# A change to a kernel

A Trainium2 kernel in Tile for eight cores. Each change is traced through the code before it is run; then its result is given, and at the end why.

## The inputs

From the reference program:

~~~python
D_MODEL = 1024
BATCH = 1
SEQ = 512
DEPTH = 1
DEC_BATCH = 1
DEC_SEQ = 2048
PAST_LEN = 128
N_Q_HEADS = 8
N_KV_HEADS = 2
HEAD_DIM = 64
WINDOW = 128
ATTN_BLOCK = 128
GLA_HEADS = 4
GLA_HEAD_K = 64
GLA_HEAD_V = 128
GLA_GATE_RANK = 16
GLA_GATE_NORMALIZER = 16.0
GLA_CHUNK = 16
N_EXPERTS = 16
EXPERT_HIDDEN = 1024
CAPACITY_FACTOR = 2
NORM_EPS = 1e-6
ATTN_Q_WIDTH = N_Q_HEADS * HEAD_DIM
ATTN_KV_WIDTH = N_KV_HEADS * HEAD_DIM
GLA_KEY_WIDTH = GLA_HEADS * GLA_HEAD_K
GLA_VAL_WIDTH = GLA_HEADS * GLA_HEAD_V
IN_SPLITS = (ATTN_Q_WIDTH, ATTN_KV_WIDTH, ATTN_KV_WIDTH, GLA_KEY_WIDTH, GLA_KEY_WIDTH,
             GLA_VAL_WIDTH, GLA_VAL_WIDTH, GLA_GATE_RANK, GLA_GATE_RANK, D_MODEL, D_MODEL)
IN_WIDTH = (ATTN_Q_WIDTH + 2 * ATTN_KV_WIDTH + 2 * GLA_KEY_WIDTH + 2 * GLA_VAL_WIDTH
            + 2 * GLA_GATE_RANK + 2 * D_MODEL)
kernel_name = 'hybrid_swa_gla_ec_encoder'
~~~

The reference program's inputs, by name, type and shape, before any split over the cores:

~~~text
x_prompt: bfloat16 [1, 512, 1024]
x_sample: bfloat16 [1, 2048, 1024]
c_prompt: bfloat16 [1, 1024]
c_sample: bfloat16 [1, 1024]
w_ada: bfloat16 [1, 1024, 6144]
b_ada: bfloat16 [1, 6144]
norm_pre_mix: bfloat16 [1, 1024]
norm_post_mix: bfloat16 [1, 1024]
w_in: bfloat16 [1, 1024, 4384]
attn_sink: bfloat16 [1, 8]
gla_wa2_fwd: bfloat16 [1, 16, 256]
gla_ba_fwd: bfloat16 [1, 256]
gla_wa2_bwd: bfloat16 [1, 16, 256]
gla_ba_bwd: bfloat16 [1, 256]
gla_norm: bfloat16 [1, 128]
w_branch_attn: bfloat16 [1, 512, 1024]
w_branch_gla: bfloat16 [1, 512, 1024]
w_out: bfloat16 [1, 1024, 1024]
norm_pre_ffn: bfloat16 [1, 1024]
norm_post_ffn: bfloat16 [1, 1024]
w_router: bfloat16 [1, 1024, 16]
w_gate_e: bfloat16 [1, 16, 1024, 1024]
w_up_e: bfloat16 [1, 16, 1024, 1024]
w_down_e: bfloat16 [1, 16, 1024, 1024]
~~~

## The kernel

This version passes the check below. Parts that the changes do not touch are left out, as marked.

~~~python
import numpy as np
import concourse.bass as bass
from concourse import mybir
from concourse.kernels.custom_comms import mesh
G8 = [list(range(8))]
MESH = ("core_a", "core_b", "hbm")
f32, f16, bf = mybir.dt.float32, mybir.dt.float16, mybir.dt.bfloat16
u16, u32 = mybir.dt.uint16, mybir.dt.uint32
ACT = mybir.ActivationFunctionType
ALU = mybir.AluOpType
AX = mybir.AxisListType
EPS = 1e-6
NEG = -60000.0
def input_shard_spec():
    return {
        "x_prompt": (None, MESH, None),
        "x_sample": (None, MESH, None),
        "w_ada": (None, None, MESH),
        "b_ada": (None, MESH),
        "w_gate_e": (None, MESH, None, None),
        "w_up_e": (None, MESH, None, None),
        "w_down_e": (None, MESH, None, None),
    }
def kernel(tc, ins, outs):
    nc = tc.nc
    V, S, P, T, SY = nc.vector, nc.scalar, nc.gpsimd, nc.tensor, nc.sync
# ... lines 27 to 32 left out
    tab_s = np.stack([np.where(ds_ <= 128, -s * ds_, NEG) for s in slopes], 1)
    tab_p = np.stack([np.where(dp_ <= 128, -s * dp_, NEG) for s in slopes], 1)
    edge = np.zeros((8, 832), np.float32)
    for c in range(8):
        ps_ = np.arange(512) + 256 * c - 128
        edge[c, :512] = np.where((ps_ >= 0) & (ps_ < 2048), 0, NEG)
        pp_ = np.arange(320) + 64 * c - 128
        edge[c, 512:] = np.where((pp_ >= 0) & (pp_ < 512), 0, NEG)
    onehot = np.zeros((8, 128, 16), np.float32)
    for c in range(8):
        onehot[c, :64, 2 * c] = 1
        onehot[c, 64:, 2 * c + 1] = 1
    mseg = np.ones((128, 4, 320), np.float32)
    mseg[:, :, 0] = 0
    mseg[:, :, 256] = 0
    isb = (np.arange(128) >= 64).astype(np.float32)
    iw = np.arange(128) % 64
    cols = np.zeros((128, 32), np.float32)
# ... lines 51 to 57 left out
    NPASS = 4
    for k in range(NPASS):
        cols[:, 8 + k] = iw * 128.0 / 64.0 ** (k + 1)
    for j in range(4):
        cols[:, 16 + j] = iw + 64 * j
    sel2 = np.zeros((2, 128), np.float32)
    sel2[0, :64] = 1
    sel2[1, 64:] = 1
    blk = (isb[:, None] == isb[None, :]).astype(np.float32)
    t_i = np.arange(128)
    mf = np.broadcast_to((t_i[:, None] <= t_i[None, :])[:, None, :], (128, 4, 128)).astype(np.float32)
    def table(name, arr):
        dt = np.float16 if name in ("tb_bs", "tb_bp", "tb_edge", "tb_eye16") else np.float32
        return nc.inline_tensor(np.ascontiguousarray(arr.astype(dt)), name=name)
    tb = {n: table("tb_" + n, a) for n, a in dict(
        bs=tab_s.reshape(128, -1), bp=np.concatenate([tab_p, 0 * tab_p]).reshape(128, -1), edge=edge, oh=onehot.reshape(8 * 128, 16),
        mseg=mseg.reshape(128, -1), cols=cols, sel2=sel2, blk=blk, mf=mf.reshape(128, -1),
        eye=np.eye(128), eye16=np.eye(128)).items()}
    pid_s = SY.partition_id()
    from contextlib import ExitStack
    es = ExitStack()
    with es:
# ... lines 80 to 82 left out
        drp = es.enter_context(tc.tile_pool(name="drp", bufs=1, space=bass.MemoryType.DRAM))
        nps = [0]
        def ps(shape=(128, 512), dt=f32):
            nps[0] += 1
            return psp.tile(list(shape), dt, name=f"ps{nps[0]}", tag="ps", bufs=8)
        def ct(name, shape, dt=f32):
            return cst.tile(list(shape), dt, name=name)
        def mm(o, l, r, start=True, stop=True):
            T.matmul(o, l, r, start=start, stop=stop)
        x_sb = ct("x_sb", [128, 3, 1024], bf)
# ... lines 93 to 97 left out
        eye32 = ct("eye32", [128, 128])
        S.dma_start(eye32[:], tb["eye"][:])
        colt = ct("colt", [128, 32])
# ... lines 101 to 107 left out
        def wt(name, shape, off, dt=bf):
            return wreg.tile(shape, dt, name=name, offset=off)
# ... lines 110 to 127 left out
        eye16 = ct("eye16", [128, 128], f16)
# ... lines 129 to 131 left out
        wr32 = ct("wr32", [128, 8, 16])
        P.dma_start(wr32[:], ins["w_router"][0].rearrange("(k p) e -> p k e", p=128))
        oh = ct("oh", [128, 16])
        SY.dma_start(oh[:], tb["oh"][bass.ds(pid_s * 128, 128), :])
        ed = ct("ed", [1, 832], f16)
        SY.dma_start(ed[:], tb["edge"][bass.ds(pid_s, 1), :])
        zer = ct("zer", [128, 1024], bf)
        V.memset(zer[:], 0.0)
        x1 = ct("x1", [128, 3, 1024], f32)
        st = ct("st", [128, 48], f32)
        PT = [128, 128, 64]
        C0 = [0, 128, 256]
        mx = ExitStack()
        act = mx.enter_context(tc.sbuf_pool(name="act", bufs=1))
        def at(name, shape, dt=f32, tag=None, bufs=1):
            return act.tile(list(shape), dt, name=name, tag=tag or name, bufs=bufs)
        th = at("th", [128, 2, 8])
# ... lines 149 to 174 left out
        mod = ct("mod", [128, 6, 8, 2])
        def vbc(i):
            return vec[:, 8 * i:8 * i + 8].unsqueeze(2).to_broadcast([128, 8, 2])
        V.scalar_tensor_tensor(mod[:, 0], av[:, 1], 1.0, vbc(0), ALU.add, ALU.mult)
# ... lines 179 to 181 left out
        V.tensor_copy(mod[:, 4], av[:, 3])
        V.tensor_tensor(mod[:, 5], av[:, 5], vbc(3), ALU.mult)
        xh = at("xh", [128, 3, 1024], f32)
        for t in range(3):
            n = PT[t]
            jk = at("jk", [128, 1024], bf)
            S.activation(jk[0:n], x_sb[0:n, t, :], ACT.Square, accum_out=st[0:n, t:t + 1])
            V.tensor_scalar(st[0:n, 4 + t:5 + t], st[0:n, t:t + 1], 1.0 / 1024, EPS, ALU.mult, ALU.add)
            P.tensor_tensor(st[0:n, 8 + t:9 + t], st[0:n, 4 + t:5 + t], colt[0:n, 5:6], ALU.pow)
            V.tensor_scalar(xh[0:n, t, :], x_sb[0:n, t, :], st[0:n, 8 + t:9 + t], None, ALU.mult)
        hT = at("hT", [128, 8, 320], f16)
        pts = [ps() for _ in range(4)]
        ptp = ps()
        for t in range(2):
            for f in range(8):
                o = pts[f // 2][:, (f % 2) * 256 + t * 128:(f % 2) * 256 + t * 128 + 128]
                T.transpose(o, xh[:, t, 128 * f:128 * f + 128], eye32[:])
        for f in range(8):
            T.transpose(ptp[:, 64 * f:64 * f + 64], xh[0:64, 2, 128 * f:128 * f + 128], eye32[0:64, 0:64])
# ... lines 201 to 210 left out
        prow = ps()
        T.transpose(prow[0:64, 0:128], mcp[:], eye32[:])
        rows = at("rows", [64, 128])
        V.tensor_copy(rows[:], prow[0:64, 0:128])
        rowd = drp.tile([64, 128], f32, name="rowd")
        S.dma_start(rowd[:], rows[:])
        def projT(lhs_fn, n=128):
            p = ps()
            for k in range(8):
                mm(p[0:n, 0:320], lhs_fn(k), hT[:, k, :], k == 0, k == 7)
            return p
        def projN(w, t, c0, c1):
            p = ps()
            for k in range(8):
                mm(p[0:PT[t], 0:c1 - c0], hT[:, k, C0[t]:C0[t] + PT[t]], w[:, k, c0:c1], k == 0, k == 7)
            return p
# ... lines 227 to 235 left out
        P.memset(evk[:, 10:12, :], 0.0)
        mesh.tile_mesh_allgather_device(tc, evk[:, 2:10, :], kvm[:], "R p f -> S p R f", replica_groups=G8)
        glT = at("glT", [65, 320], f16)
        V.memset(glT[64:65, :], 1.0)
# ... lines 240 to 243 left out
        for d, (nm, r0) in enumerate((("fwd", 0), ("bwd", 32))):
# ... lines 245 to 285 left out
        V.scalar_tensor_tensor(ro[:], Gt[:, :, 128:129], colt[:, 2:3], ro[:], ALU.mult, ALU.add)
        def bc(a, n):
            return a.to_broadcast([128, 4, n])
        xs_ = at("xst", [128, 4, 320], tag="g3")
# ... lines 290 to 294 left out
        kst = at("kst", [128, 3, 4, 128], f16)
# ... lines 296 to 312 left out
        rcv = at("rcv", [128, 8, 132], f16)
# ... lines 314 to 340 left out
        X = at("X", [128, 4, 320], tag="g2")
        for t, rc in enumerate((63, 191, 287)):
# ... lines 343 to 363 left out
        F, B = slice(0, 64), slice(64, 128)
# ... lines 365 to 369 left out
        bs = wt("bs", [128, 8, 384], 0, f16)
        S.dma_start(bs[:].rearrange("p h k -> p (h k)"), tb["bs"][:])
        bp = wt("bp", [128, 8, 320], 6144, f16)
# ... lines 373 to 391 left out
        atT = at("atT", [128, 4, 320], f16)
        sm = at("sm", [128, 3, 5, 8])
        for t in range(3):
# ... lines 395 to 413 left out
            for h in range(8):
# ... lines 415 to 425 left out
                for b in range(nb):
                    vv = vblk[t + b] if t < 2 else vwp[:, b, :]
                    mm(po[64 * g:64 * g + 64, j, 0:n], vv[:, 64 * g:64 * g + 64], PTs[0:bl, b, 0:n], b == 0, b == nb - 1)
            V.tensor_copy(atT[:, :, C0[t]:C0[t] + n], po[:, :, 0:n])
        grs = at("grs", [128, 4, 320], tag="g2")
        for h in range(4):
# ... lines 432 to 448 left out
        w_o = wt("w_o", [128, 8, 1024], 36864)
        SY.dma_start(w_o[:], ins["w_out"][0].rearrange("(k p) n -> p k n", p=128))
        rd = rowd[:].rearrange("(s v f) p -> s (v f p)", s=2, v=4)
        growS = wt("growS", [128, 3, 1024], 0, f32)
        growP = wt("growP", [64, 3, 1024], 53248, f32)
        rd = rowd[:].rearrange("(s v f) p -> s (v f p)", s=2, v=4)
        SY.dma_start(growS[:].rearrange("p v d -> p (v d)"), rd[0:1, 0:3072].to_broadcast([128, 3072]))
        SY.dma_start(growP[:].rearrange("p v d -> p (v d)"), rd[1:2, 0:3072].to_broadcast([64, 3072]))
# ... lines 457 to 463 left out
        for o, sl_ in ((AoF, F), (AoB, B)):
# ... lines 465 to 498 left out
        mT = at("mT", [128, 8, 320], f16, tag="hT")
        for f in range(8):
# ... lines 501 to 510 left out
            V.scalar_tensor_tensor(m2[:], tgg[f // 4][:, f % 4, :], 1.0, p[:, 0:320], ALU.add, ALU.mult)
            P.tensor_tensor(mT[:, f, :], m1[:], m2[:], ALU.add)
        h2 = at("h2", [128, 3, 1024], f32, tag="xh")
        hs = at("hs", [128, 3, 1024], f16, tag="hs6")
        h2T = [at(f"h2T{i}", [128, 4, 320], tag=tg_) for i, tg_ in enumerate(("g0", "g4"))]
        h2S = drp.tile([8, 256, 1024], f16, name="h2S")
        h2P = drp.tile([8, 64, 1024], f16, name="h2P")
        lg = at("lg", [128, 3, 16])
        V.memset(lg[64:128, 2, :], 0.0)
        for t in range(3):
            n = PT[t]
            grow = growS if t < 2 else growP
            pp = [ps(), ps()]
            for c in range(2):
                for k in range(8):
                    mm(pp[c][0:n, :], mT[:, k, C0[t]:C0[t] + n], w_o[:, k, 512 * c:512 * c + 512], k == 0, k == 7)
            for c in range(2):
                jk = at("jk", [128, 512], bf)
                S.activation(jk[0:n], pp[c][0:n, :], ACT.Square, accum_out=st[0:n, 12 + 2 * t + c:13 + 2 * t + c])
            sb = st[0:n, 18 + t:19 + t]
            V.tensor_tensor(sb, st[0:n, 12 + 2 * t:13 + 2 * t], st[0:n, 13 + 2 * t:14 + 2 * t], ALU.add)
            V.tensor_scalar(sb, sb, 0.25 / 1024, EPS, ALU.mult, ALU.add)
            rb = st[0:n, 21 + t:22 + t]
            P.tensor_tensor(rb, sb, colt[0:n, 5:6], ALU.pow)
            V.tensor_scalar(rb, rb, 0.5, None, ALU.mult)
            for c in range(2):
                cs = slice(512 * c, 512 * c + 512)
                V.scalar_tensor_tensor(x1[0:n, t, cs], pp[c][0:n, :], rb, grow[0:n, 0, cs], ALU.mult, ALU.mult)
            P.tensor_tensor(x1[0:n, t, :], x1[0:n, t, :], x_sb[0:n, t, :], ALU.add)
            jk = at("jk", [128, 1024], bf)
            S.activation(jk[0:n], x1[0:n, t, :], ACT.Square, accum_out=st[0:n, 24 + t:25 + t])
            sc = st[0:n, 27 + t:28 + t]
# ... lines 543 to 545 left out
            V.scalar_tensor_tensor(h2[0:n, t, :], x1[0:n, t, :], rc, grow[0:n, 1, :], ALU.mult, ALU.mult)
            V.tensor_tensor(h2[0:n, t, :], h2[0:n, t, :], grow[0:n, 2, :], ALU.add)
            S.copy(hs[0:n, t, :], h2[0:n, t, :])
            for f in range(0, 8, 4):
                p = ps((128, 4, 128))
                for i in range(4):
                    T.transpose(p[:, i, 0:n], h2[0:n, t, 128 * (f + i):128 * (f + i) + 128], eye32[0:n, 0:n])
                (V.tensor_copy if f else S.copy)(h2T[f // 4][:, :, C0[t]:C0[t] + n], p[:, :, 0:n])
            p = ps()
            for k in range(8):
                mm(p[0:n, 0:16], h2T[k // 4][:, k % 4, C0[t]:C0[t] + n], wr32[:, k, :], k == 0, k == 7)
            V.tensor_copy(lg[0:n, t, :], p[0:n, 0:16])
# ... lines 558 to 560 left out
        ex = at("ex", [128, 3, 16])
        S.activation(ex[:], lg[:], ACT.Exp)
        lsum = at("lsum", [128, 3, 1])
# ... lines 564 to 567 left out
        V.reciprocal(lsum[:], lsum[:])
        V.tensor_tensor(ex[:], ex[:], lsum[:].to_broadcast([128, 3, 16]), ALU.mult)
# ... lines 570 to 574 left out
        v2 = drp.tile([2, 8, 320], f32, name="v2")
        mesh.tile_mesh_alltoall_device(tc, v2[:], laT[:], "R (S e) t -> S e R t", replica_groups=G8)
        afS = drp.tile([8, 2, 128, 16], f32, name="afS")
        afP = drp.tile([8, 64, 16], f32, name="afP")
        for t in range(2):
            mesh.tile_mesh_allgather_device(tc, afS[:, t], ex[:, t, :], "R p e -> S R p e", replica_groups=G8)
        mesh.tile_mesh_allgather_device(tc, afP[:], ex[0:64, 2, :], "R p e -> S R p e", replica_groups=G8)
# ... lines 582 to 586 left out
        W = {}
        for e in range(2):
            for i, nm in enumerate(("w_gate_e", "w_up_e")):
                w = wt(f"{nm}{e}", [128, 8, 1024], 16384 * (2 * e + i))
                SY.dma_start(w[:], ins[nm][0][e].rearrange("(k p) n -> p k n", p=128))
                W[e, i] = w
        yS = drp.tile([2048, 1024], bf, name="yS")
        yP = drp.tile([512, 1024], bf, name="yP")
        for i in range(8):
            SY.dma_start(yS[256 * i:256 * i + 256, :].rearrange("(p r) d -> p r d", r=2), zer[:].unsqueeze(1).to_broadcast([128, 2, 1024]))
        for i in range(2):
            SY.dma_start(yP[256 * i:256 * i + 256, :].rearrange("(p r) d -> p r d", r=2), zer[:].unsqueeze(1).to_broadcast([128, 2, 1024]))
        mo = es.enter_context(tc.sbuf_pool(name="mo", bufs=1, reuse_waits="tile"))
        def mt(name, shape, dt=f32, tag=None, bufs=1):
            return mo.tile(list(shape), dt, name=name, tag=tag or name, bufs=bufs)
        for e in range(2):
# ... lines 603 to 605 left out
        vS = mt("vS", [128, 2048])
        vP = mt("vP", [128, 512])
        for e in range(2):
            (SY, S)[e].dma_start(vS[64 * e:64 * e + 64, :].rearrange("p (r q) -> p r q", r=8),
                                 v2[e:e + 1, :, 0:256].to_broadcast([64, 8, 256]))
            (SY, S)[e].dma_start(vP[64 * e:64 * e + 64, :].rearrange("p (r q) -> p r q", r=8),
                                 v2[e:e + 1, :, 256:320].to_broadcast([64, 8, 64]))
        jS = mt("jS", [128, 2048], bf)
        jP = mt("jP", [128, 512], bf)
        lo = mt("lo", [128, 2])
        lom = mt("lom", [128, 2])
        thr = mt("thr", [128, 2])
        cnt = mt("cnt", [128, 2])
        ind = mt("ind", [128, 2], bf)
        V.memset(lo[:], -128.0)
        V.tensor_scalar(thr[:], lo[:], colt[:, 8:9], None, ALU.add)
        for k in range(NPASS):
            w = 128.0 / 64.0 ** (k + 1)
            V.tensor_scalar(lom[:], lo[:], -w, None, ALU.add)
            V.tensor_scalar(jS[:], vS[:], thr[:, 0:1], None, ALU.is_ge, ALU.add, accum_out=cnt[:, 0:1])
            V.tensor_scalar(jP[:], vP[:], thr[:, 1:2], None, ALU.is_ge, ALU.add, accum_out=cnt[:, 1:2])
            V.tensor_tensor(ind[:], cnt[:], colt[:, 6:8], ALU.is_ge)
            p = ps()
            mm(p[:, 0:2], blkb[:], ind[:])
            V.scalar_tensor_tensor(lo[:], p[:, 0:2], w, lom[:], ALU.mult, ALU.add)
            if k + 1 < NPASS:
                V.tensor_scalar(thr[:], lo[:], colt[:, 9 + k:10 + k], None, ALU.add)
        mS = mt("mS", [128, 2048], f16)
        mP = mt("mP", [128, 512], f16)
        cS = mt("cS", [128, 2048], f16)
        cP = mt("cP", [128, 512], f16)
        V.tensor_scalar(mP[:], vP[:], lo[:, 1:2], None, ALU.is_ge)
        V.tensor_tensor_scan(cP[:], mP[:], mP[:], 0.0, ALU.add, ALU.max)
        V.tensor_scalar(mS[:], vS[:], lo[:, 0:1], None, ALU.is_ge)
        V.tensor_tensor_scan(cS[:], mS[:], mS[:], 0.0, ALU.add, ALU.max)
        idf = mt("idf", [128, 5])
        jc = mt("jc", [128, 2048], f16, tag="jS")
        V.tensor_scalar(jc[:, 0:512], cP[:], colt[:, 16:17], None, ALU.is_le, ALU.add, accum_out=idf[:, 4:5])
        for j in range(4):
            V.tensor_scalar(jc[:], cS[:], colt[:, 16 + j:17 + j], None, ALU.is_le, ALU.add, accum_out=idf[:, j:j + 1])
        idu = mt("idu", [128, 5], u32)
        V.tensor_copy(idu[:], idf[:])
        order = [4, 0, 1, 2, 3]
        xg = {}
        gt_ = mt("gt_", [128, 5, 16])
        for j in order:
            srcx = h2P[:].rearrange("r p d -> (r p) d") if j == 4 else h2S[:].rearrange("r p d -> (r p) d")
            srca = afP[:].rearrange("r p e -> (r p) e") if j == 4 else afS[:].rearrange("r t p e -> (r t p) e")
            xg[j] = mt(f"xg{j}", [128, 1024], f16)
            P.indirect_dma_start(out=xg[j][:], out_offset=None, in_=srcx,
                                 in_offset=bass.IndirectOffsetOnAxis(ap=idu[:, j:j + 1], axis=0))
            P.indirect_dma_start(out=gt_[:, j, :], out_offset=None, in_=srca,
                                 in_offset=bass.IndirectOffsetOnAxis(ap=idu[:, j:j + 1], axis=0))
        ig = mt("ig", [128, 2, 5])
        V.tensor_copy(ig[:, 0, :], idf[:])
        V.tensor_tensor(gt_[:], gt_[:], oh[:].unsqueeze(1).to_broadcast([128, 5, 16]), ALU.mult)
        V.tensor_reduce(ig[:, 1, :].unsqueeze(2), gt_[:], AX.X, ALU.add)
        ie, ge = {}, {}
        for e in range(2):
            p = ps((128, 2, 3))
            mm(p[0:64, :, :], eye32[:, 64 * e:64 * e + 64], ig[:, :, 0:5:2])
            mm(p[64:128, :, 0:2], eye32[:, 64 * e:64 * e + 64], ig[:, :, 1:4:2])
            gg = mt(f"gg{e}", [128, 3])
            ii = mt(f"ii{e}", [128, 3], u32)
            V.tensor_copy(gg[0:64], p[0:64, 1, :])
            V.tensor_copy(gg[64:128, 0:2], p[64:128, 1, 0:2])
            V.tensor_copy(ii[0:64], p[0:64, 0, :])
            V.tensor_copy(ii[64:128, 0:2], p[64:128, 0, 0:2])
            ie[e], ge[e] = ii, gg
        xT = [mt(f"xT{e}", [128, 8, 320], f16) for e in range(2)]
        for n_, j in enumerate(order):
            for half in range(2):
                p = ps((128, 4, 128), f16)
                for i in range(4):
                    f = 4 * half + i
                    T.transpose(p[:, i, :], xg[j][:, 128 * f:128 * f + 128], eye16[:])
                for e in range(2):
                    (V.tensor_copy if e else S.copy)(
                        xT[e][:, 4 * half:4 * half + 4, 64 * j:64 * j + 64], p[:, :, 64 * e:64 * e + 64])
# ... lines 685 to 712 left out
        g2S = mt("g2S", [128, 1024], f32, tag="mS")
        g2P = mt("g2P", [64, 1024], f32, tag="cS")
        SY.dma_start(g2S[:], rd[0:1, 3072:4096].to_broadcast([128, 1024]))
        SY.dma_start(g2P[:], rd[1:2, 3072:4096].to_broadcast([64, 1024]))
        eyeb = mt("eyeb", [128, 128], bf)
        V.tensor_copy(eyeb[:], eye32[:])
# ... lines 719 to 750 left out
~~~

## The check

Each version is built for the chip and then run in the instruction-level simulator with its race detector on. The run must end, and the outputs must be finite and agree with the reference within bounds. A version can fail by a data race, a semaphore race, a deadlock, NaN or inf, wrong values, a read of memory that it has not written, or a refusal by the build. The simulator fills memory that was never written with NaN and refuses most reads of bytes that still belong to an earlier tile. Tile gives a tile its slot at its first write; tiles of one tag take their slots in the order in which the code first writes them, while other ready work may be reordered; a deadlock over slots is found when the kernel is built.

## Change 1, to the kernel above

~~~diff
--- before.py
+++ after.py
@@ -38,10 +38,6 @@
         edge[c, :512] = np.where((ps_ >= 0) & (ps_ < 2048), 0, NEG)
         pp_ = np.arange(320) + 64 * c - 128
         edge[c, 512:] = np.where((pp_ >= 0) & (pp_ < 512), 0, NEG)
-    onehot = np.zeros((8, 128, 16), np.float32)
-    for c in range(8):
-        onehot[c, :64, 2 * c] = 1
-        onehot[c, 64:, 2 * c + 1] = 1
     mseg = np.ones((128, 4, 320), np.float32)
     mseg[:, :, 0] = 0
     mseg[:, :, 256] = 0
@@ -60,18 +56,26 @@
         cols[:, 8 + k] = iw * 128.0 / 64.0 ** (k + 1)
     for j in range(4):
         cols[:, 16 + j] = iw + 64 * j
-    sel2 = np.zeros((2, 128), np.float32)
-    sel2[0, :64] = 1
-    sel2[1, 64:] = 1
+    itab = np.full((128, 2, 320), -1e5, np.float32)
+    for e in range(2):
+        itab[64 * e:64 * e + 64, e, 0:256] = np.arange(256)
+        itab[64 * e:64 * e + 64, e, 256:320] = np.arange(64)
+    tri = ((isb[:, None] == isb[None, :]) & (iw[:, None] < iw[None, :])).astype(np.float32)
+    i32 = np.broadcast_to(np.arange(32)[None, :], (128, 32))
+    cols[:, 20] = 32 * iw
+    cols[:, 21] = 8 * iw
+    cols[:, 22], cols[:, 23] = np.arange(128), np.arange(128) + 128
+    NA = 896
+    cols[:, 6], cols[:, 7] = 256 - NA / 2, 64 - 512 / 2
     blk = (isb[:, None] == isb[None, :]).astype(np.float32)
     t_i = np.arange(128)
     mf = np.broadcast_to((t_i[:, None] <= t_i[None, :])[:, None, :], (128, 4, 128)).astype(np.float32)
     def table(name, arr):
-        dt = np.float16 if name in ("tb_bs", "tb_bp", "tb_edge", "tb_eye16") else np.float32
+        dt = np.float16 if name in ("tb_bs", "tb_bp", "tb_edge", "tb_eye16", "tb_itab") else np.float32
         return nc.inline_tensor(np.ascontiguousarray(arr.astype(dt)), name=name)
     tb = {n: table("tb_" + n, a) for n, a in dict(
-        bs=tab_s.reshape(128, -1), bp=np.concatenate([tab_p, 0 * tab_p]).reshape(128, -1), edge=edge, oh=onehot.reshape(8 * 128, 16),
-        mseg=mseg.reshape(128, -1), cols=cols, sel2=sel2, blk=blk, mf=mf.reshape(128, -1),
+        bs=tab_s.reshape(128, -1), bp=np.concatenate([tab_p, 0 * tab_p]).reshape(128, -1), edge=edge,
+        mseg=mseg.reshape(128, -1), cols=cols, itab=itab.reshape(128, -1), tri=tri, i32=i32, blk=blk, mf=mf.reshape(128, -1),
         eye=np.eye(128), eye16=np.eye(128)).items()}
     pid_s = SY.partition_id()
     from contextlib import ExitStack
@@ -131,12 +135,14 @@
         P.dma_start(blkb[:], tb["blk"][:])
         wr32 = ct("wr32", [128, 8, 16])
         P.dma_start(wr32[:], ins["w_router"][0].rearrange("(k p) e -> p k e", p=128))
-        oh = ct("oh", [128, 16])
-        SY.dma_start(oh[:], tb["oh"][bass.ds(pid_s * 128, 128), :])
+        eyeb = ct("eyeb", [128, 128], bf)
+        P.dma_start(eyeb[:], tb["eye"][:])
+        trit = ct("trit", [128, 128])
+        S.dma_start(trit[:], tb["tri"][:])
+        i32t = ct("i32t", [128, 32])
+        S.dma_start(i32t[:], tb["i32"][:])
         ed = ct("ed", [1, 832], f16)
         SY.dma_start(ed[:], tb["edge"][bass.ds(pid_s, 1), :])
-        zer = ct("zer", [128, 1024], bf)
-        V.memset(zer[:], 0.0)
         x1 = ct("x1", [128, 3, 1024], f32)
         st = ct("st", [128, 48], f32)
         PT = [128, 128, 64]
@@ -145,6 +151,8 @@
         act = mx.enter_context(tc.sbuf_pool(name="act", bufs=1))
         def at(name, shape, dt=f32, tag=None, bufs=1):
             return act.tile(list(shape), dt, name=name, tag=tag or name, bufs=bufs)
+        wo_my = at("wo_my", [128, 1024], bf, tag="rcv")
+        SY.dma_start(wo_my[:], ins["w_out"][0][bass.ds(pid_s * 128, 128), :])
         th = at("th", [128, 2, 8])
         S.activation(th[:], cT[:], ACT.Tanh, scale=0.5)
         sl = at("sl", [128, 2, 8])
@@ -181,23 +189,25 @@
         V.scalar_tensor_tensor(mod[:, 3], av[:, 4], 1.0, vbc(2), ALU.add, ALU.mult)
         V.tensor_copy(mod[:, 4], av[:, 3])
         V.tensor_tensor(mod[:, 5], av[:, 5], vbc(3), ALU.mult)
-        xh = at("xh", [128, 3, 1024], f32)
+        dg = at("dg", [128, 3, 2, 128], bf, tag="kst")
         for t in range(3):
             n = PT[t]
             jk = at("jk", [128, 1024], bf)
             S.activation(jk[0:n], x_sb[0:n, t, :], ACT.Square, accum_out=st[0:n, t:t + 1])
             V.tensor_scalar(st[0:n, 4 + t:5 + t], st[0:n, t:t + 1], 1.0 / 1024, EPS, ALU.mult, ALU.add)
-            P.tensor_tensor(st[0:n, 8 + t:9 + t], st[0:n, 4 + t:5 + t], colt[0:n, 5:6], ALU.pow)
-            V.tensor_scalar(xh[0:n, t, :], x_sb[0:n, t, :], st[0:n, 8 + t:9 + t], None, ALU.mult)
+            r_ = st[0:n, 8 + t:9 + t]
+            P.tensor_tensor(r_, st[0:n, 4 + t:5 + t], colt[0:n, 5:6], ALU.pow)
+            V.tensor_scalar(dg[0:n, t, 0, 0:n], eyeb[0:n, 0:n], r_, None, ALU.mult)
+            V.scalar_tensor_tensor(dg[0:n, t, 1, 0:n], eyeb[0:n, 0:n], r_, dg[0:n, t, 0, 0:n], ALU.mult, ALU.subtract)
         hT = at("hT", [128, 8, 320], f16)
         pts = [ps() for _ in range(4)]
         ptp = ps()
-        for t in range(2):
+        for t in range(3):
+            n = PT[t]
             for f in range(8):
-                o = pts[f // 2][:, (f % 2) * 256 + t * 128:(f % 2) * 256 + t * 128 + 128]
-                T.transpose(o, xh[:, t, 128 * f:128 * f + 128], eye32[:])
-        for f in range(8):
-            T.transpose(ptp[:, 64 * f:64 * f + 64], xh[0:64, 2, 128 * f:128 * f + 128], eye32[0:64, 0:64])
+                o = pts[f // 2][:, (f % 2) * 256 + t * 128:(f % 2) * 256 + t * 128 + 128] if t < 2 else ptp[:, 64 * f:64 * f + 64]
+                for hl in range(2):
+                    mm(o, x_sb[0:n, t, 128 * f:128 * f + 128], dg[0:n, t, hl, 0:n], hl == 0, hl == 1)
         for f in range(8):
             src = pts[f // 2][:, (f % 2) * 256:(f % 2) * 256 + 256]
             if f % 2:
@@ -210,10 +220,63 @@
         P.tensor_copy(mcp[:].rearrange("p (s v f) -> p v f s", s=2, v=4), mod[:, 2:6])
         prow = ps()
         T.transpose(prow[0:64, 0:128], mcp[:], eye32[:])
-        rows = at("rows", [64, 128])
+        rows = at("rows", [64, 128], f16)
         V.tensor_copy(rows[:], prow[0:64, 0:128])
-        rowd = drp.tile([64, 128], f32, name="rowd")
+        rowd = drp.tile([64, 128], f16, name="rowd")
         S.dma_start(rowd[:], rows[:])
+        xT_ = at("xTr", [128, 8, 320], bf, tag="g4")
+        for f in range(0, 8, 2):
+            p = ps((128, 2, 320), bf)
+            for i in range(2):
+                for t in range(3):
+                    T.transpose(p[:, i, C0[t]:C0[t] + PT[t]], x_sb[0:PT[t], t, 128 * (f + i):128 * (f + i) + 128],
+                                eyeb[0:PT[t], 0:PT[t]])
+            S.copy(xT_[:, f:f + 2, :], p[:])
+        wa = at("wa", [128, 8, 2, 16], tag="k16")
+        wq = at("wq", [128, 8, 2, 16], tag="qo16")
+        wsum = at("wsum", [128, 8, 2, 16], tag="atT")
+        wa16 = at("wa16", [128, 8, 2, 2, 16], f16)
+        wq16 = at("wq16", [128, 8, 2, 2, 16], f16)
+        wrb = wr32[:].unsqueeze(2).to_broadcast([128, 8, 2, 16])
+        def mb(i):
+            return mod[:, i].unsqueeze(3).to_broadcast([128, 8, 2, 16])
+        P.tensor_tensor(wa[:], wrb, mb(3), ALU.mult)
+        P.tensor_tensor(wq[:], wa[:], mb(2), ALU.mult)
+        P.tensor_tensor(wsum[:], wrb, mb(4), ALU.mult)
+        for w_, h_ in ((wa, wa16), (wq, wq16)):
+            P.tensor_copy(h_[:, :, :, 0, :], w_[:])
+            P.tensor_tensor(h_[:, :, :, 1, :], w_[:], h_[:, :, :, 0, :], ALU.subtract)
+        ws2 = at("ws2", [128, 32])
+        V.tensor_reduce(ws2[:].unsqueeze(2), wsum[:].rearrange("p k s e -> p (s e) k"), AX.X, ALU.add)
+        on32 = at("on32", [128, 128], tag="m2")
+        P.memset(on32[:], 1.0)
+        p = ps()
+        mm(p[:, 0:32], on32[:], ws2[:])
+        c0 = at("c0", [128, 2, 16])
+        V.tensor_copy(c0[:].rearrange("p s e -> p (s e)"), p[:, 0:32])
+        woT = at("woT", [128, 8, 128], bf, tag="rs")
+        p = ps((128, 8, 128), bf)
+        for k in range(8):
+            T.transpose(p[:, k, :], wo_my[:, 128 * k:128 * k + 128], eyeb[:])
+        S.copy(woT[:], p[:])
+        p = ps((128, 2, 2, 16))
+        for k in range(8):
+            mm(p[:], woT[:, k, :], wq16[:, k], k == 0, k == 7)
+        m2f = at("m2f", [128, 2, 16])
+        V.tensor_copy(m2f[:], p[:, :, 0, :])
+        V.tensor_tensor(m2f[:], m2f[:], p[:, :, 1, :], ALU.add)
+        m2h = at("m2h", [128, 2, 2, 16], f16)
+        V.tensor_copy(m2h[:, :, 0, :], m2f[:])
+        V.tensor_tensor(m2h[:, :, 1, :], m2f[:], m2h[:, :, 0, :], ALU.subtract)
+        M2 = at("M2", [128, 8, 64], f16)
+        lgx = at("lgx", [128, 3, 16])
+        for t in range(3):
+            n, s_ = PT[t], 0 if t < 2 else 1
+            p = ps((128, 2, 16))
+            for k in range(8):
+                mm(p[0:n], xT_[:, k, C0[t]:C0[t] + n], wa16[:, k, s_], k == 0, k == 7)
+            V.tensor_copy(lgx[0:n, t, :], p[0:n, 0, :])
+            V.tensor_tensor(lgx[0:n, t, :], lgx[0:n, t, :], p[0:n, 1, :], ALU.add)
         def projT(lhs_fn, n=128):
             p = ps()
             for k in range(8):
@@ -235,6 +298,8 @@
         P.memset(evk[:, 0:2, :], 0.0)
         P.memset(evk[:, 10:12, :], 0.0)
         mesh.tile_mesh_allgather_device(tc, evk[:, 2:10, :], kvm[:], "R p f -> S p R f", replica_groups=G8)
+        mesh.tile_mesh_allgather_device(tc, M2[:], m2h[:].rearrange("p s h e -> p (s h e)"), "R p f -> S p R f",
+                                        replica_groups=G8)
         glT = at("glT", [65, 320], f16)
         V.memset(glT[64:65, :], 1.0)
         p = projT(lambda k: wgl[:, k, :], 64)
@@ -427,6 +492,14 @@
                     vv = vblk[t + b] if t < 2 else vwp[:, b, :]
                     mm(po[64 * g:64 * g + 64, j, 0:n], vv[:, 64 * g:64 * g + 64], PTs[0:bl, b, 0:n], b == 0, b == nb - 1)
             V.tensor_copy(atT[:, :, C0[t]:C0[t] + n], po[:, :, 0:n])
+        zer = at("zer", [128, 1024], bf, tag="kst")
+        P.memset(zer[:], 0.0)
+        yS = drp.tile([2048, 1024], bf, name="yS")
+        yP = drp.tile([512, 1024], bf, name="yP")
+        for i in range(8):
+            SY.dma_start(yS[256 * i:256 * i + 256, :].rearrange("(p r) d -> p r d", r=2), zer[:].unsqueeze(1).to_broadcast([128, 2, 1024]))
+        for i in range(2):
+            SY.dma_start(yP[256 * i:256 * i + 256, :].rearrange("(p r) d -> p r d", r=2), zer[:].unsqueeze(1).to_broadcast([128, 2, 1024]))
         grs = at("grs", [128, 4, 320], tag="g2")
         for h in range(4):
             p = projT(lambda k: w_r[:, k, 128 * h:128 * h + 128])
@@ -449,8 +522,8 @@
         w_o = wt("w_o", [128, 8, 1024], 36864)
         SY.dma_start(w_o[:], ins["w_out"][0].rearrange("(k p) n -> p k n", p=128))
         rd = rowd[:].rearrange("(s v f) p -> s (v f p)", s=2, v=4)
-        growS = wt("growS", [128, 3, 1024], 0, f32)
-        growP = wt("growP", [64, 3, 1024], 53248, f32)
+        growS = wt("growS", [128, 3, 1024], 0, f16)
+        growP = wt("growP", [64, 3, 1024], 6144, f16)
         rd = rowd[:].rearrange("(s v f) p -> s (v f p)", s=2, v=4)
         SY.dma_start(growS[:].rearrange("p v d -> p (v d)"), rd[0:1, 0:3072].to_broadcast([128, 3072]))
         SY.dma_start(growP[:].rearrange("p v d -> p (v d)"), rd[1:2, 0:3072].to_broadcast([64, 3072]))
@@ -510,51 +583,57 @@
             m2 = at("m2", [128, 320], f32)
             V.scalar_tensor_tensor(m2[:], tgg[f // 4][:, f % 4, :], 1.0, p[:, 0:320], ALU.add, ALU.mult)
             P.tensor_tensor(mT[:, f, :], m1[:], m2[:], ALU.add)
-        h2 = at("h2", [128, 3, 1024], f32, tag="xh")
         hs = at("hs", [128, 3, 1024], f16, tag="hs6")
-        h2T = [at(f"h2T{i}", [128, 4, 320], tag=tg_) for i, tg_ in enumerate(("g0", "g4"))]
         h2S = drp.tile([8, 256, 1024], f16, name="h2S")
         h2P = drp.tile([8, 64, 1024], f16, name="h2P")
         lg = at("lg", [128, 3, 16])
         V.memset(lg[64:128, 2, :], 0.0)
+        plg = ps((128, 3, 2, 16))
+        for t in range(3):
+            n, s_ = PT[t], 0 if t < 2 else 1
+            for k in range(8):
+                mm(plg[0:n, t], mT[:, k, C0[t]:C0[t] + n], M2[:, k, 32 * s_:32 * s_ + 32], k == 0, k == 7)
+        lgm = at("lgm", [128, 3, 16])
         for t in range(3):
             n = PT[t]
-            grow = growS if t < 2 else growP
-            pp = [ps(), ps()]
+            V.tensor_copy(lgm[0:n, t], plg[0:n, t, 0, :])
+            V.tensor_tensor(lgm[0:n, t], lgm[0:n, t], plg[0:n, t, 1, :], ALU.add)
+        po_ = {}
+        for t in range(3):
+            n = PT[t]
+            po_[t] = [ps(), ps()]
             for c in range(2):
                 for k in range(8):
-                    mm(pp[c][0:n, :], mT[:, k, C0[t]:C0[t] + n], w_o[:, k, 512 * c:512 * c + 512], k == 0, k == 7)
+                    mm(po_[t][c][0:n, :], mT[:, k, C0[t]:C0[t] + n], w_o[:, k, 512 * c:512 * c + 512], k == 0, k == 7)
+        gm = at("gm", [128, 3, 1024], f32, tag="xh")
+        for t in range(3):
+            n, s_ = PT[t], 0 if t < 2 else 1
+            grow = growS if t < 2 else growP
+            pp = po_[t]
             for c in range(2):
+                cs = slice(512 * c, 512 * c + 512)
                 jk = at("jk", [128, 512], bf)
                 S.activation(jk[0:n], pp[c][0:n, :], ACT.Square, accum_out=st[0:n, 12 + 2 * t + c:13 + 2 * t + c])
+                V.tensor_tensor(gm[0:n, t, cs], pp[c][0:n, :], grow[0:n, 0, cs], ALU.mult)
             sb = st[0:n, 18 + t:19 + t]
             V.tensor_tensor(sb, st[0:n, 12 + 2 * t:13 + 2 * t], st[0:n, 13 + 2 * t:14 + 2 * t], ALU.add)
-            V.tensor_scalar(sb, sb, 0.25 / 1024, EPS, ALU.mult, ALU.add)
+            V.tensor_scalar(sb, sb, 1.0 / 1024, 4 * EPS, ALU.mult, ALU.add)
             rb = st[0:n, 21 + t:22 + t]
             P.tensor_tensor(rb, sb, colt[0:n, 5:6], ALU.pow)
-            V.tensor_scalar(rb, rb, 0.5, None, ALU.mult)
-            for c in range(2):
-                cs = slice(512 * c, 512 * c + 512)
-                V.scalar_tensor_tensor(x1[0:n, t, cs], pp[c][0:n, :], rb, grow[0:n, 0, cs], ALU.mult, ALU.mult)
-            P.tensor_tensor(x1[0:n, t, :], x1[0:n, t, :], x_sb[0:n, t, :], ALU.add)
+            V.scalar_tensor_tensor(x1[0:n, t, :], gm[0:n, t, :], rb, x_sb[0:n, t, :], ALU.mult, ALU.add)
             jk = at("jk", [128, 1024], bf)
             S.activation(jk[0:n], x1[0:n, t, :], ACT.Square, accum_out=st[0:n, 24 + t:25 + t])
+            P.tensor_tensor(gm[0:n, t, :], x1[0:n, t, :], grow[0:n, 1, :], ALU.mult)
             sc = st[0:n, 27 + t:28 + t]
             V.tensor_scalar(sc, st[0:n, 24 + t:25 + t], 1.0 / 1024, EPS, ALU.mult, ALU.add)
             rc = st[0:n, 30 + t:31 + t]
             P.tensor_tensor(rc, sc, colt[0:n, 5:6], ALU.pow)
-            V.scalar_tensor_tensor(h2[0:n, t, :], x1[0:n, t, :], rc, grow[0:n, 1, :], ALU.mult, ALU.mult)
-            V.tensor_tensor(h2[0:n, t, :], h2[0:n, t, :], grow[0:n, 2, :], ALU.add)
-            S.copy(hs[0:n, t, :], h2[0:n, t, :])
-            for f in range(0, 8, 4):
-                p = ps((128, 4, 128))
-                for i in range(4):
-                    T.transpose(p[:, i, 0:n], h2[0:n, t, 128 * (f + i):128 * (f + i) + 128], eye32[0:n, 0:n])
-                (V.tensor_copy if f else S.copy)(h2T[f // 4][:, :, C0[t]:C0[t] + n], p[:, :, 0:n])
-            p = ps()
-            for k in range(8):
-                mm(p[0:n, 0:16], h2T[k // 4][:, k % 4, C0[t]:C0[t] + n], wr32[:, k, :], k == 0, k == 7)
-            V.tensor_copy(lg[0:n, t, :], p[0:n, 0:16])
+            V.scalar_tensor_tensor(lg[0:n, t, :], lgm[0:n, t, :], rb, lgx[0:n, t, :], ALU.mult, ALU.add)
+            V.scalar_tensor_tensor(lg[0:n, t, :], lg[0:n, t, :], rc, c0[0:n, s_, :], ALU.mult, ALU.add)
+        for t in range(3):
+            n = PT[t]
+            grow = growS if t < 2 else growP
+            V.scalar_tensor_tensor(hs[0:n, t, :], gm[0:n, t, :], st[0:n, 30 + t:31 + t], grow[0:n, 2, :], ALU.mult, ALU.add)
         lm = at("lm", [128, 3, 1])
         V.tensor_reduce(lm[:], lg[:], AX.X, ALU.max)
         V.tensor_tensor(lg[:], lg[:], lm[:].to_broadcast([128, 3, 16]), ALU.subtract)
@@ -565,8 +644,6 @@
         lns = at("lns", [128, 3, 1])
         S.activation(lns[:], lsum[:], ACT.Ln)
         V.tensor_tensor(lg[:], lg[:], lns[:].to_broadcast([128, 3, 16]), ALU.subtract)
-        V.reciprocal(lsum[:], lsum[:])
-        V.tensor_tensor(ex[:], ex[:], lsum[:].to_broadcast([128, 3, 16]), ALU.mult)
         laT = at("laT", [16, 320])
         p = ps()
         for t in range(3):
@@ -574,114 +651,144 @@
         V.tensor_scalar(laT[:], p[0:16, 0:320], -128.0, None, ALU.max)
         v2 = drp.tile([2, 8, 320], f32, name="v2")
         mesh.tile_mesh_alltoall_device(tc, v2[:], laT[:], "R (S e) t -> S e R t", replica_groups=G8)
-        afS = drp.tile([8, 2, 128, 16], f32, name="afS")
-        afP = drp.tile([8, 64, 16], f32, name="afP")
-        for t in range(2):
-            mesh.tile_mesh_allgather_device(tc, afS[:, t], ex[:, t, :], "R p e -> S R p e", replica_groups=G8)
-        mesh.tile_mesh_allgather_device(tc, afP[:], ex[0:64, 2, :], "R p e -> S R p e", replica_groups=G8)
         for t in range(2):
             mesh.tile_mesh_allgather_device(tc, h2S[:, 128 * t:128 * t + 128, :], hs[:, t, :], "R p f -> S R p f",
                                             replica_groups=G8)
         mesh.tile_mesh_allgather_device(tc, h2P[:], hs[0:64, 2, :], "R p f -> S R p f", replica_groups=G8)
         mx.close()
         W = {}
-        for e in range(2):
-            for i, nm in enumerate(("w_gate_e", "w_up_e")):
-                w = wt(f"{nm}{e}", [128, 8, 1024], 16384 * (2 * e + i))
-                SY.dma_start(w[:], ins[nm][0][e].rearrange("(k p) n -> p k n", p=128))
-                W[e, i] = w
-        yS = drp.tile([2048, 1024], bf, name="yS")
-        yP = drp.tile([512, 1024], bf, name="yP")
-        for i in range(8):
-            SY.dma_start(yS[256 * i:256 * i + 256, :].rearrange("(p r) d -> p r d", r=2), zer[:].unsqueeze(1).to_broadcast([128, 2, 1024]))
-        for i in range(2):
-            SY.dma_start(yP[256 * i:256 * i + 256, :].rearrange("(p r) d -> p r d", r=2), zer[:].unsqueeze(1).to_broadcast([128, 2, 1024]))
+        for e, i, nm, off in ((0, 0, "w_gate_e", 53248), (0, 1, "w_up_e", 20480), (1, 0, "w_gate_e", 36864),
+                              (1, 1, "w_up_e", 0)):
+            w = wt(f"{nm}{e}", [128, 8, 1024], off)
+            SY.dma_start(w[:], ins[nm][0][e].rearrange("(k p) n -> p k n", p=128))
+            W[e, i] = w
         mo = es.enter_context(tc.sbuf_pool(name="mo", bufs=1, reuse_waits="tile"))
         def mt(name, shape, dt=f32, tag=None, bufs=1):
             return mo.tile(list(shape), dt, name=name, tag=tag or name, bufs=bufs)
+        vS = mt("vS", [128, 2048])
+        vP = mt("vP", [128, 512])
+        vB = mt("vB", [128, 40])
+        itabt = mt("itabt", [128, 2, 320], f16)
+        for e in range(2):
+            h_ = slice(64 * e, 64 * e + 64)
+            S.dma_start(vS[h_, :].rearrange("p (r q) -> p r q", r=8), v2[e:e + 1, :, 0:256].to_broadcast([64, 8, 256]))
+            S.dma_start(vP[h_, :].rearrange("p (r q) -> p r q", r=8), v2[e:e + 1, :, 256:320].to_broadcast([64, 8, 64]))
+        for e in range(2):
+            for r in range(8):
+                b_ = slice(64 * e + 8 * r, 64 * e + 8 * r + 8)
+                q_ = (SY, S)[e]
+                q_.dma_start(vB[b_, 0:32], v2[e, r, 0:256].rearrange("(b i) -> b i", i=32))
+                q_.dma_start(vB[b_, 32:40], v2[e, r, 256:320].rearrange("(b i) -> b i", i=8))
+        S.dma_start(itabt[:].rearrange("p e s -> p (e s)"), tb["itab"][:])
         for e in range(2):
             w = mt(f"wd{e}", [128, 8, 1024], bf)
             SY.dma_start(w[:], ins["w_down_e"][0][e].rearrange("(k p) n -> p k n", p=128))
             W[e, 2] = w
-        vS = mt("vS", [128, 2048])
-        vP = mt("vP", [128, 512])
-        for e in range(2):
-            (SY, S)[e].dma_start(vS[64 * e:64 * e + 64, :].rearrange("p (r q) -> p r q", r=8),
-                                 v2[e:e + 1, :, 0:256].to_broadcast([64, 8, 256]))
-            (SY, S)[e].dma_start(vP[64 * e:64 * e + 64, :].rearrange("p (r q) -> p r q", r=8),
-                                 v2[e:e + 1, :, 256:320].to_broadcast([64, 8, 64]))
+        ND = 2048 - NA
         jS = mt("jS", [128, 2048], bf)
-        jP = mt("jP", [128, 512], bf)
+        jA = mt("jA", [128, 1024], bf)
         lo = mt("lo", [128, 2])
         lom = mt("lom", [128, 2])
+        thA = mt("thA", [128, 2])
+        thN = mt("thN", [128, 2])
         thr = mt("thr", [128, 2])
-        cnt = mt("cnt", [128, 2])
+        nth = mt("nth", [128, 2])
+        cd = mt("cd", [128, 2])
+        ca = mt("ca", [128, 2])
         ind = mt("ind", [128, 2], bf)
         V.memset(lo[:], -128.0)
+        V.memset(cd[:], 0.0)
         V.tensor_scalar(thr[:], lo[:], colt[:, 8:9], None, ALU.add)
+        V.tensor_scalar(nth[:], thr[:], -1.0, None, ALU.mult)
         for k in range(NPASS):
             w = 128.0 / 64.0 ** (k + 1)
             V.tensor_scalar(lom[:], lo[:], -w, None, ALU.add)
-            V.tensor_scalar(jS[:], vS[:], thr[:, 0:1], None, ALU.is_ge, ALU.add, accum_out=cnt[:, 0:1])
-            V.tensor_scalar(jP[:], vP[:], thr[:, 1:2], None, ALU.is_ge, ALU.add, accum_out=cnt[:, 1:2])
-            V.tensor_tensor(ind[:], cnt[:], colt[:, 6:8], ALU.is_ge)
+            if k + 1 < NPASS:
+                V.tensor_scalar(thA[:], lom[:], colt[:, 9 + k:10 + k], None, ALU.add)
+                V.tensor_scalar(thN[:], thA[:], -1.0, None, ALU.mult)
+            S.activation(jA[:, 0:512], vP[:], ACT.Sign, bias=nth[:, 1:2], accum_out=ca[:, 1:2])
+            S.activation(jA[:, 0:NA], vS[:, ND:2048], ACT.Sign, bias=nth[:, 0:1], accum_out=ca[:, 0:1])
+            V.tensor_scalar(jS[:, 0:ND], vS[:, 0:ND], thr[:, 0:1], None, ALU.is_ge, ALU.add, accum_out=cd[:, 0:1])
+            V.scalar_tensor_tensor(ca[:], ca[:], 0.5, cd[:], ALU.mult, ALU.add)
+            V.tensor_tensor(ind[:], ca[:], colt[:, 6:8], ALU.is_ge)
             p = ps()
             mm(p[:, 0:2], blkb[:], ind[:])
+            if k + 1 < NPASS:
+                V.scalar_tensor_tensor(nth[:], p[:, 0:2], -w, thN[:], ALU.mult, ALU.add)
+                V.scalar_tensor_tensor(thr[:], p[:, 0:2], w, thA[:], ALU.mult, ALU.add)
             V.scalar_tensor_tensor(lo[:], p[:, 0:2], w, lom[:], ALU.mult, ALU.add)
-            if k + 1 < NPASS:
-                V.tensor_scalar(thr[:], lo[:], colt[:, 9 + k:10 + k], None, ALU.add)
-        mS = mt("mS", [128, 2048], f16)
-        mP = mt("mP", [128, 512], f16)
-        cS = mt("cS", [128, 2048], f16)
-        cP = mt("cP", [128, 512], f16)
-        V.tensor_scalar(mP[:], vP[:], lo[:, 1:2], None, ALU.is_ge)
-        V.tensor_tensor_scan(cP[:], mP[:], mP[:], 0.0, ALU.add, ALU.max)
-        V.tensor_scalar(mS[:], vS[:], lo[:, 0:1], None, ALU.is_ge)
-        V.tensor_tensor_scan(cS[:], mS[:], mS[:], 0.0, ALU.add, ALU.max)
-        idf = mt("idf", [128, 5])
-        jc = mt("jc", [128, 2048], f16, tag="jS")
-        V.tensor_scalar(jc[:, 0:512], cP[:], colt[:, 16:17], None, ALU.is_le, ALU.add, accum_out=idf[:, 4:5])
-        for j in range(4):
-            V.tensor_scalar(jc[:], cS[:], colt[:, 16 + j:17 + j], None, ALU.is_le, ALU.add, accum_out=idf[:, j:j + 1])
-        idu = mt("idu", [128, 5], u32)
-        V.tensor_copy(idu[:], idf[:])
-        order = [4, 0, 1, 2, 3]
+        mB = mt("mB", [128, 40])
+        rB = mt("rB", [128, 82])
+        SS, SP = slice(0, 32), slice(32, 40)
+        V.tensor_scalar(mB[:, SS], vB[:, SS], lo[:, 0:1], None, ALU.is_ge)
+        V.tensor_scalar(mB[:, SP], vB[:, SP], lo[:, 1:2], None, ALU.is_ge)
+        V.tensor_tensor_scan(rB[:, SS], mB[:, SS], mB[:, SS], 0.0, ALU.add, ALU.max)
+        V.tensor_tensor_scan(rB[:, SP], mB[:, SP], mB[:, SP], 0.0, ALU.add, ALU.max)
+        tot = mt("tot", [128, 2])
+        V.tensor_copy(tot[:], rB[:, 31:40:8])
+        pre = mt("pre", [128, 2])
+        p = ps()
+        mm(p[:, 0:2], trit[:], tot[:])
+        V.tensor_copy(pre[:], p[:, 0:2])
+        V.tensor_tensor(tot[:], tot[:], pre[:], ALU.add)
+        V.tensor_scalar(rB[:, SS], rB[:, SS], pre[:, 0:1], None, ALU.add)
+        V.tensor_scalar(rB[:, SP], rB[:, SP], pre[:, 1:2], None, ALU.add)
+        V.tensor_copy(rB[:, 40:42], colt[:, 20:22])
+        V.tensor_copy(rB[:, 42:82], vB[:])
+        oA = mt("oA", [128, 2, 320], f16)
+        oH = mt("oH", [128, 2, 320], f32)
+        for i, sl_ in enumerate((slice(0, 256), slice(256, 320))):
+            V.tensor_scalar(oA[:, :, sl_], itabt[:, :, sl_], pre[:, i:i + 1], None, ALU.is_ge)
+            V.scalar_tensor_tensor(oH[:, :, sl_], itabt[:, :, sl_], tot[:, i:i + 1], oA[:, :, sl_], ALU.is_lt, ALU.mult)
+        ie, ge = {}, {}
         xg = {}
-        gt_ = mt("gt_", [128, 5, 16])
-        for j in order:
-            srcx = h2P[:].rearrange("r p d -> (r p) d") if j == 4 else h2S[:].rearrange("r p d -> (r p) d")
-            srca = afP[:].rearrange("r p e -> (r p) e") if j == 4 else afS[:].rearrange("r t p e -> (r t p) e")
-            xg[j] = mt(f"xg{j}", [128, 1024], f16)
-            P.indirect_dma_start(out=xg[j][:], out_offset=None, in_=srcx,
-                                 in_offset=bass.IndirectOffsetOnAxis(ap=idu[:, j:j + 1], axis=0))
-            P.indirect_dma_start(out=gt_[:, j, :], out_offset=None, in_=srca,
-                                 in_offset=bass.IndirectOffsetOnAxis(ap=idu[:, j:j + 1], axis=0))
-        ig = mt("ig", [128, 2, 5])
-        V.tensor_copy(ig[:, 0, :], idf[:])
-        V.tensor_tensor(gt_[:], gt_[:], oh[:].unsqueeze(1).to_broadcast([128, 5, 16]), ALU.mult)
-        V.tensor_reduce(ig[:, 1, :].unsqueeze(2), gt_[:], AX.X, ALU.add)
-        ie, ge = {}, {}
         for e in range(2):
-            p = ps((128, 2, 3))
-            mm(p[0:64, :, :], eye32[:, 64 * e:64 * e + 64], ig[:, :, 0:5:2])
-            mm(p[64:128, :, 0:2], eye32[:, 64 * e:64 * e + 64], ig[:, :, 1:4:2])
-            gg = mt(f"gg{e}", [128, 3])
+            pq = ps((128, 3, 128))
+            for m in range(3):
+                n = 128 if m < 2 else 64
+                mm(pq[0:n, m, 0:82], oH[:, e, 128 * m:128 * m + n], rB[:])
+            le = mt("le", [128, 3, 32], f32, bufs=2)
+            idf = mt(f"idf{e}", [128, 3])
+            cn = mt(f"cn{e}", [128, 3, 1])
+            V.memset(cn[:], 0.0)
+            V.tensor_tensor(le[:, 0:2, :], pq[:, 0:2, 0:32], colt[:, 22:24].unsqueeze(2).to_broadcast([128, 2, 32]), ALU.is_le)
+            V.tensor_tensor(le[0:64, 2, 0:8], pq[0:64, 2, 32:40], colt[0:64, 22:23].to_broadcast([64, 8]), ALU.is_le)
+            V.tensor_reduce(cn[:, 0:2], le[:, 0:2, :], AX.X, ALU.add)
+            V.tensor_reduce(cn[0:64, 2], le[0:64, 2, 0:8], AX.X, ALU.add)
+            V.tensor_tensor(idf[:, 0:2], cn[:, 0:2, 0], pq[:, 0:2, 40], ALU.add)
+            V.tensor_tensor(idf[0:64, 2:3], cn[0:64, 2], pq[0:64, 2, 41:42], ALU.add)
             ii = mt(f"ii{e}", [128, 3], u32)
-            V.tensor_copy(gg[0:64], p[0:64, 1, :])
-            V.tensor_copy(gg[64:128, 0:2], p[64:128, 1, 0:2])
-            V.tensor_copy(ii[0:64], p[0:64, 0, :])
-            V.tensor_copy(ii[64:128, 0:2], p[64:128, 0, 0:2])
-            ie[e], ge[e] = ii, gg
+            V.tensor_copy(ii[:, 0:2], idf[:, 0:2])
+            V.tensor_copy(ii[0:64, 2:3], idf[0:64, 2:3])
+            ie[e] = ii
+            for m in range(3):
+                n = 128 if m < 2 else 64
+                srcx = h2P[:].rearrange("r p d -> (r p) d") if m == 2 else h2S[:].rearrange("r p d -> (r p) d")
+                xg[e, m] = mt(f"xg{e}{m}", [128, 1024], f16)
+                P.indirect_dma_start(out=xg[e, m][0:n], out_offset=None, in_=srcx,
+                                     in_offset=bass.IndirectOffsetOnAxis(ap=ii[0:n, m:m + 1], axis=0))
+            gg = mt(f"gg{e}", [128, 3, 1])
+            gv = mt("gv", [128, 3, 32], f32, bufs=2)
+            V.tensor_tensor(gv[:, 0:2], i32t[:].unsqueeze(1).to_broadcast([128, 2, 32]), cn[:, 0:2].to_broadcast([128, 2, 32]), ALU.is_equal)
+            V.tensor_tensor(gv[0:64, 2, 0:8], i32t[0:64, 0:8], cn[0:64, 2].to_broadcast([64, 8]), ALU.is_equal)
+            V.tensor_tensor(gv[:, 0:2], gv[:, 0:2], pq[:, 0:2, 42:74], ALU.mult)
+            V.tensor_tensor(gv[0:64, 2, 0:8], gv[0:64, 2, 0:8], pq[0:64, 2, 74:82], ALU.mult)
+            V.tensor_reduce(gg[:, 0:2], gv[:, 0:2], AX.X, ALU.add)
+            V.tensor_reduce(gg[0:64, 2], gv[0:64, 2, 0:8], AX.X, ALU.add)
+            S.activation(gg[:, 0:2], gg[:, 0:2], ACT.Exp)
+            S.activation(gg[0:64, 2], gg[0:64, 2], ACT.Exp)
+            ge[e] = gg[:, :, 0]
         xT = [mt(f"xT{e}", [128, 8, 320], f16) for e in range(2)]
-        for n_, j in enumerate(order):
-            for half in range(2):
-                p = ps((128, 4, 128), f16)
-                for i in range(4):
-                    f = 4 * half + i
-                    T.transpose(p[:, i, :], xg[j][:, 128 * f:128 * f + 128], eye16[:])
-                for e in range(2):
-                    (V.tensor_copy if e else S.copy)(
-                        xT[e][:, 4 * half:4 * half + 4, 64 * j:64 * j + 64], p[:, :, 64 * e:64 * e + 64])
+        for e in range(2):
+            for m in range(3):
+                n = 128 if m < 2 else 64
+                for half in range(2):
+                    p = ps((128, 4, 128), f16)
+                    for i in range(4):
+                        f = 4 * half + i
+                        T.transpose(p[:, i, 0:n], xg[e, m][0:n, 128 * f:128 * f + 128], eye16[0:n, 0:n])
+                    (V.tensor_copy if half else S.copy)(
+                        xT[e][:, 4 * half:4 * half + 4, 128 * m:128 * m + n], p[:, :, 0:n])
         hid = [mt(f"hid{e}", [128, 8, 320], bf) for e in range(2)]
         for e in range(2):
             for f in range(8):
@@ -710,12 +817,10 @@
                 kw_ = dict(compute_op=ALU.add) if e else {}
                 P.indirect_dma_start(out=dst[:], out_offset=bass.IndirectOffsetOnAxis(ap=ie[e][0:n, m:m + 1], axis=0),
                                      in_=ys[0:n, :], in_offset=None, **kw_)
-        g2S = mt("g2S", [128, 1024], f32, tag="mS")
-        g2P = mt("g2P", [64, 1024], f32, tag="cS")
+        g2S = mt("g2S", [128, 1024], f16, tag="mS")
+        g2P = mt("g2P", [64, 1024], f16, tag="cS")
         SY.dma_start(g2S[:], rd[0:1, 3072:4096].to_broadcast([128, 1024]))
         SY.dma_start(g2P[:], rd[1:2, 3072:4096].to_broadcast([64, 1024]))
-        eyeb = mt("eyeb", [128, 128], bf)
-        V.tensor_copy(eyeb[:], eye32[:])
         ySv = yS[:].rearrange("(s q) d -> s q d", s=8)
         yPv = yP[:].rearrange("(s q) d -> s q d", s=8)
         for t in (2, 0, 1):
~~~

### Trace

1. Hunks, in order.
 - Tables: `onehot` and `sel2` go; `itab` (128×2×320, stored f16), `tri`, `i32` and cols 20-23 come; cols 6 and 7 are rewritten.
 - Constants: `oh` and `zer` go; `eyeb`, `trit`, `i32t` come. `wo_my` takes tag `rcv`.
 - `xh` with fp32 transposes becomes `dg` (tag `kst`) with pairs of bf16 matmuls into `pts`/`ptp`.
 - `rows`/`rowd` become f16. New router pre-product: `xTr` (g4), `wa` (k16), `wq` (qo16), `wsum` (atT), `woT` (rs), `M2`, `lgx`, `c0`, plus an allgather.
 - `zer` takes tag `kst`, and the clears of `yS`/`yP` move up. `growS`/`growP` become f16.
 - Output stage: `plg`, `po_`, `gm` (xh), logits formed algebraically.
 - Gate allgathers go; expert weights get new offsets.
 - Selection: counts split over Vector and Scalar; ranks come from `vB`, `rB`, `oA`, `oH`, `pq`; gathers run per expert; gates from `gv`.
 - `g2S`/`g2P` become f16, and `eyeb` is no longer made late.

2. The pairs into `pts`. `mm(o, ..., hl == 0, hl == 1)` runs two matmuls per 128-column slice, with two values of f sharing a bank. Does f=1's start clear f=0's bits? It does, but f=0's second product has been issued by then in code order, so its sum is complete. Same-bank TensorE instructions keep queue order. For t=2, `ptp` holds 8×64 = 512 fp32, one bank. `dg[...,0]` is bf16(r) on the diagonal and `dg[...,1]` the remainder; only `[0:n, 0:n]` is written and read. bf16 times f16 already occurs in `projT`, where `wt` defaults to bf16 and `hT` is f16.

3. PSUM counts. bf16 `(128,8,128)` is 2048 bytes and `(128,2,320)` is 1280. `po_` holds six banks while `plg` holds one: seven of eight, and `lgm` copies release `plg`. Two `pq` tiles plus transposes also fit. Transposes write bf16 from bf16 and f16 from f16, with even runs.

4. Tags. `wo_my` (2048 bytes) precedes `rcv` (2112) and is last read by the `woT` transposes, which do not depend on `rcv`. `dg` (1536) precedes `kst` (3072), and `zer` (2048) follows it. `xTr` is 5120 bytes, the size the old g4 tile had. No first write here waits on a later reader in the printed lines. Some holders of `k16`, `rs` and `qo16` are in left-out lines.

5. Router algebra. `rb` = (ss/1024 + 4·EPS)^-0.5 equals 0.5·(0.25·ss/1024 + EPS)^-0.5, the old value. `x1 = gm*rb + x`. The logits are (`lgm*rb + lgx)*rc + c0`, with wa = wr·mod3, wq = wa·mod2 and c0 the column sum of wr·mod4, matching h2. `M2[:, k, 32*s_:+32]` is the (h,e) pair of sample s from rank k, whose rows are 128k to 128k+127 of `w_out`. `lg[64:128,2]` keeps its memset. These agree.

6. Weights. The new top is 53248+16384 = 69632, against 65536 printed before. The region's size is in left-out lines, so this stays open. The four weights do not overlap: 0-16384, 20480-36864, 36864-53248, 53248-69632.

7. Threshold search. On the last 896 columns, Sign gives gt−lt, so count ≈ cd + ca/2 + 448, compared with 256 through 256−448. For the 512 columns the constant is 64−256. `cd[:,1]` is zeroed. For k=0, `thA` = lom + col 9 and `thr` = p·w + thA = new lo + col 9. At k=3 the update is skipped. Legal and consistent.

8. `vB`. For e, r, partitions 64e+8r to +7 hold blocks of 32 and of 8; all 128 partitions and 40 columns get written. `rB[:,31:40:8]` picks 31 and 39. `rB` fills 0-39, 40-41, 42-81: all 82 columns before the matmul. `tri` is strictly lower, so `pre` is the exclusive prefix within an expert. Ties aside, `cn + 32·iw` gives the slot, which matches `h2S` rows r·256+p.

9. The mask table. `itab = np.full((128, 2, 320), -1e5, np.float32)`, and rows 64e to 64e+63 are overwritten only for their own e. So `itab[0:64, 1, :]` and `itab[64:128, 0, :]` stay at -1e5. `table` now has `"tb_itab"` in its f16 list, and `arr.astype(dt)` runs on it. What does -1e5 become? The largest finite f16 is 65504, so the conversion gives -inf. The file's other f16 masks use NEG = -60000.0, which fits. Half of the table, 128×320 values, is -inf.

10. Where it goes. `S.dma_start(itabt[:]..., tb["itab"][:])` puts the infinities in SBUF. Then `V.tensor_scalar(oA[:, :, sl_], itabt[:, :, sl_], pre..., is_ge)` reads them. Does arithmetic hide it? -inf >= pre is 0, -inf < tot is 1, and 1·0 = 0: `oH` would be right and finite. So no wrong value comes out. But an inf on the way is itself a failure of the check, and both the DMA and the compare consume it on every core and every schedule. No line clamps it.

11. Remaining places. `cn[0:64,2]` is [64,1], matching the reduce of 8 columns. `gv`'s multiply has one PSUM input. `gg[64:128,2]` and `ii[64:128,2]` are unwritten but the printed uses take `[0:n]`. `eyeb` and `trit` are written early; the `eyeb` cast is issued from GpSimd, which the Trainium skill requires for a casting DMA. `yS` is cleared ahead of the scatters, and Tile orders those through the DRAM tile. `sel2` and `oh` have no printed reader left.

12. Weighing. Races, slots and shapes close on the printed lines; the weight region is unresolved. The certain fact is -inf in an f16 table, loaded and read by Vector. Its effect on outputs is nil, so a pass depends on inputs not being tested for finiteness. The expected first failure is a non-finite value met at `itabt`.

Verdict before the run: it produces NaN or inf (chance of passing: 30 in 100).

### Result

The version produced NaN or inf.

~~~text
concourse.bass_interp.WorkerFailure: Worker process crashed during simulation: 1 (exit code 1), 3 (exit code 1), 4 (exit code 1), 5 (exit code 1)
Worker 1 raised bass_rust.NonfiniteError: tb_itab has 40960 nonfinite elements, 50%
(The other workers' errors are in this exception's `raised`, and on stderr.)
~~~

## Trying a fix

Steps 9 and 10 already found this fault. The message's `tb_itab has 40960 nonfinite elements, 50%` is the 128×320 half that `itab` leaves at -1e5, infinite once `table` casts it to f16. The repair is a finite mask value below every `pre`; `NEG`, -60000.0, fits f16 and keeps the table's dtype.

~~~diff
--- before.py
+++ after.py
@@ -57,5 +57,5 @@
     for j in range(4):
         cols[:, 16 + j] = iw + 64 * j
-    itab = np.full((128, 2, 320), -1e5, np.float32)
+    itab = np.full((128, 2, 320), NEG, np.float32)
     for e in range(2):
         itab[64 * e:64 * e + 64, e, 0:256] = np.arange(256)
~~~

-60000.0 is finite in f16, and since `pre` is never negative, `is_ge` still gives 0 there and `oH` stays 0. The other values, 0 to 255, are exact. The run stopped at the table, so what comes later in the run is untried: the rank and gate arithmetic. That arithmetic is the main doubt. Chance of passing: 66 in 100.

The patched version passed the check.

The patched version was not run on a chip. The run confirms that the finite table passes the check, and with it the tags, the offsets up to 69632 and the later arithmetic, in the simulator only. The patch cures the fault: no infinity remains in the stored table `tb_itab`, nothing is clamped or switched off, and no part of the change is given up. By the arithmetic of step 10 the mask in `oH` is the same with either value, so the patch removes what the check objects to and changes no output. No printed line shows another place to mend: the printed float16 masks already use `NEG`.

## Why change 1 failed

The rule that decides the case is the range of float16, whose largest finite magnitude is 65504; it is arithmetic on the code. That a nonfinite table stops the run comes from the message. Before the change the printed float16 masks took `NEG`, which fits, and there was no `itab`.

On a chip (not run) the same arithmetic should give the same mask; what the message shows is the checker's objection to the table.

The trace in hindsight. The forecast was right; step 9 decided it, from the `astype` to float16, and step 10 traced why the mask itself would stay right.

Step 8 is false in "`tri` is strictly lower": `iw[:, None] < iw[None, :]` makes it strictly upper, row below column. The exclusive prefix it then states is correct, since the matmul contracts over rows.

Step 12 is false in "met at `itabt`": the message names `tb_itab`, the table itself.

Step 6's doubt about the weight region rested on left-out lines; the patched version keeps those offsets, so the space suffices. Step 4 left some tag holders unseen; the pass settles them for the simulator.

To carry over. When a change adds a constant table with a large sentinel of either sign, check the sentinel against the range of the type in which the table is stored (65504 for float16), even if only comparisons read it.
